# A change to a kernel

A Trainium2 kernel in raw Bass. Each change is traced through the code before it is run; then its result is given, and at the end why.

## The inputs

From the reference program:

~~~python
D_MODEL = 1024
BATCH = 1
SEQ = 256
DEPTH = 2
GRID_W = 64
CTX_LEN = 256
EPS = 1e-6
HEAD_DIM = 64
ATT_HEADS = D_MODEL // 128
ATT_KV_HEADS = ATT_HEADS // 4
ATT_GROUP = ATT_HEADS // ATT_KV_HEADS
WINDOW = 128
BLOCK = 128
ROPE_THETA = 10000.0
ATT_W = ATT_HEADS * HEAD_DIM
KV_W = ATT_KV_HEADS * HEAD_DIM
GLA_HEADS = D_MODEL // 256
GLA_DK = 64
GLA_DV = 64
GLA_LOWRANK = 16
GLA_TAU = 16.0
GLA_CHUNK = 64
GLA_KW = GLA_HEADS * GLA_DK
GLA_VW = GLA_HEADS * GLA_DV
CONV_CH = D_MODEL // 4
CONV_K = 3
MIX_W = ATT_W + GLA_VW + CONV_CH
IN_SIZES = (ATT_W, KV_W, KV_W, GLA_KW, GLA_KW, GLA_VW, GLA_VW, GLA_VW, GLA_LOWRANK, GLA_LOWRANK, CONV_CH, CONV_CH, CONV_CH)
IN_W = ATT_W + 2 * KV_W + 2 * GLA_KW + 3 * GLA_VW + 2 * GLA_LOWRANK + 3 * CONV_CH
D_FF = ((8 * D_MODEL // 3 + 127) // 128) * 128
N_EXPERTS = 8
TOP_K = 2
D_FF_EXPERT = D_FF // 2
N_DENSE = (DEPTH + 1) // 2
N_MOE = DEPTH // 2
kernel_name = 'hybrid_parallel_heads_dit_block'
F32 = jnp.float32
def setup_inputs(seed: int = 0) -> dict:
    key = jax.random.key(seed)
    ks = jax.random.split(key, 24)
    D = D_MODEL
    nrm = lambda k, shape, s: jax.random.normal(k, shape, F32) * s
    return {
        'x': nrm(ks[0], (BATCH, SEQ, D), 1.0),
        'c': nrm(ks[1], (BATCH, D), 1.0),
        'ctx': nrm(ks[2], (BATCH, CTX_LEN, D), 1.0),
        'c_ctx': nrm(ks[3], (D,), 1.0),
        'w_mod': nrm(ks[4], (DEPTH, D, 6 * D), 0.5 * D ** -0.5),
        'b_mod': nrm(ks[5], (DEPTH, 6 * D), 0.02),
        'norm1_g': 1.0 + nrm(ks[6], (DEPTH, D), 0.05),
        'norm2_g': 1.0 + nrm(ks[7], (DEPTH, D), 0.05),
        'w_in': nrm(ks[8], (DEPTH, D, IN_W), D ** -0.5),
        'w_out': nrm(ks[9], (DEPTH, MIX_W, D), MIX_W ** -0.5),
        'attn_sink': nrm(ks[10], (DEPTH, ATT_HEADS), 0.5),
        'gla_w2_f': nrm(ks[11], (DEPTH, GLA_LOWRANK, GLA_KW), GLA_LOWRANK ** -0.5),
        'gla_b_f': nrm(ks[12], (DEPTH, GLA_KW), 0.5),
        'gla_w2_b': nrm(ks[13], (DEPTH, GLA_LOWRANK, GLA_KW), GLA_LOWRANK ** -0.5),
        'gla_b_b': nrm(ks[14], (DEPTH, GLA_KW), 0.5),
        'gla_norm_g': 1.0 + nrm(ks[15], (DEPTH, GLA_DV), 0.05),
        'conv_w': nrm(ks[16], (DEPTH, CONV_K, CONV_CH), CONV_K ** -0.5),
        'ffn_w_gu': nrm(ks[17], (N_DENSE, D, 2 * D_FF), D ** -0.5),
        'ffn_w_down': nrm(ks[18], (N_DENSE, D_FF, D), D_FF ** -0.5),
        'router_w': nrm(ks[19], (N_MOE, D, N_EXPERTS), D ** -0.5),
        'expert_w_gu': nrm(ks[20], (N_MOE, N_EXPERTS, D, 2 * D_FF_EXPERT), D ** -0.5),
        'expert_w_down': nrm(ks[21], (N_MOE, N_EXPERTS, D_FF_EXPERT, D), D_FF_EXPERT ** -0.5),
        'final_norm_g': 1.0 + nrm(ks[22], (D,), 0.05),
    }
def setup_inputs(seed=0):
    import zlib
    import numpy as np
    out = dict(_drawn_inputs(seed))
    spreads = {}
    factors = {'attn_sink': 27.296, 'gla_norm_g': 3.801}
    for name, (base, spread) in spreads.items():
        noise = np.random.default_rng([zlib.crc32(name.encode()), seed]).standard_normal(out[name].shape)
        drawn = base * np.exp(spread * noise) if base else spread * noise
        out[name] = __import__('jax').numpy.asarray(drawn.astype(out[name].dtype))
    for name, factor in factors.items():
        out[name] = (out[name] * factor).astype(out[name].dtype)
    return out
~~~

## The kernel

This version passes the check below. Parts that the changes do not touch are left out, as marked.

~~~python
from contextlib import ExitStack
import numpy as np
import concourse.bass as bass
from concourse import mybir
F32 = mybir.dt.float32
F32R = mybir.dt.float32r
I32 = mybir.dt.int32
U32 = mybir.dt.uint32
ALU = mybir.AluOpType
ACT = mybir.ActivationFunctionType
AX = mybir.AxisListType
P = 128
D = 1024
KT = D // P
CTX, LAT = 256, 256
T = CTX + LAT
NTT = T // P
EPS = 1e-6
LAYERS = 2
HEADS, HD = 8, 64
AT = HEADS * HD // P
CH = 64
NCH = T // CH
GT = 2
TAU = 16.0
FM = 16
FJ = 11
HE = 5
FG = 6
NE = 8
MODT = 6 * D // P
UNIT = KT * P
DUNIT = FJ * P
R = 5
RE = 10
H = 3
PROJ, OUT, BLOCK = FM + 8, KT, 2 * FJ + KT
M0 = 16
SQ0 = 4
LA, LK, LQ, AK, SB, SC, SX, AQ = 0, 1, 3, 5, 6, 8, 10, 12
def build(nc, d, out):
    ctx = ExitStack()
    with ctx:
        def sb(name, shape, dt=F32, stack=ctx):
            return stack.enter_context(nc.sbuf_tensor(name, shape, dt))
# ... lines 46 to 48 left out
        xT = sb("xT", [P, KT, T])
        ident = sb("ident", [P, P])
        rot = sb("rot", [P, P])
        ones = sb("ones", [P, P])
        cos = sb("cos", [P, LAT])
        sin = sb("sin", [P, LAT])
        amask = sb("amask", [P, 2, P])
        gmask = sb("gmask", [P, 2, P], I32)
        reset = sb("reset", [P, T])
        iota = sb("iota", [P, NE])
# ... lines 59 to 62 left out
        b_mod = sb("b_mod", [P, LAYERS, 2 * MODT])
        norm_g = sb("norm_g", [P, LAYERS, 2, 2 * KT])
        final_g = sb("final_g", [P, KT])
        sink = sb("sink", [P, LAYERS, HEADS])
        w2 = sb("w2", [CH, LAYERS, GT * P])
        gla_b = sb("gla_b", [P, LAYERS, 2, GT])
        gla_g = sb("gla_g", [P, LAYERS])
        conv_w = sb("conv_w", [P, LAYERS, 3, 2])
        router = sb("router", [P, KT, NE])
        mod = sb("mod", [P, LAYERS, 2 * MODT])
        gain = sb("gain", [P, LAYERS, 2, 2 * KT])
# ... lines 74 to 78 left out
        negsink = sb("negsink", [P, LAYERS, HEADS])
# ... lines 80 to 129 left out
        before = sb("before", [P, P], F32, region)
# ... lines 131 to 151 left out
        vt = sb("vt", [P, NTT, 384], F32, region)
# ... lines 153 to 170 left out
        ps = ctx.enter_context(nc.psum_tensor("ps", [P, 8, 512], F32))
        def sem(name):
            return ctx.enter_context(nc.semaphore(name))
        def sems(name, n):
            return [sem(f"{name}{i}") for i in range(n)]
# ... lines 176 to 182 left out
        modT_done = sem("modT_done")
        mod_out = sem("mod_out")
# ... lines 185 to 191 stand in the diff
        sq_added = sem("sq_added")
        sumsq_done = sem("sumsq_done")
        xn_ready = sem("xn_ready")
        rs_ready = sem("rs_ready")
        hf_ready = sem("hf_ready")
        hhi_done = sem("hhi_done")
# ... lines 198 to 204 stand in the diff
        abs_done = sems("abs_done", LAYERS)
        sp_ready = sems("sp_ready", LAYERS)
# ... lines 207 to 216 left out
        o_done = sems("o_done", LAYERS)
        o_out = sems("o_out", LAYERS)
# ... lines 219 to 225 stand in the diff
        s_done = sems("s_done", LAYERS)
        negm_ready = sems("negm_ready", LAYERS)
# ... lines 228 to 280 left out
        def pairs(n0, n1):
            return [("mod", n // (MODT // 2), n % (MODT // 2) * 2 + h) for n in range(n0, n1) for h in range(2)]
        START_PAIRS, GLA_PAIRS = M0 // 2, [8, 16]
        PROJ_STAGE = [[("fm", l, m) for m in range(5)] + [("tv", l, i) for i in range(4)]
                      + [("fm", l, m) for m in range(5, 10)] + [("tg", l, i) for i in range(4)]
                      + [("fm", l, m) for m in range(10, FM)] for l in range(LAYERS)]
        PROJ_PAIR = {}
        for n in range(H - 1, PROJ):
            if START_PAIRS + len(PROJ_PAIR) < MODT // 2:
                PROJ_PAIR[n] = START_PAIRS + len(PROJ_PAIR)
        assert len(PROJ_PAIR) == MODT // 2 - START_PAIRS
        PAIR_GLA = [MODT // 2, MODT // 2 + GLA_PAIRS[0]]
# ... lines 293 to 301 stand in the diff
        late0 = pairs(PAIR_GLA[0], PAIR_GLA[1]) + outs[0][H:]
        stream0 = pairs(0, START_PAIRS // 2) + proj0 + late0
        stream1 = PROJ_STAGE[1] + outs[1][:H] + pairs(PAIR_GLA[1], MODT) + outs[1][H:]
        stream = stream0 + [("ffn", 0, r) for r in range(2 * BLOCK)] + stream1 + [("expert", 1, r) for r in range(RE)]
        assert OUT - H == R
        weights = [p for p, unit in enumerate(stream) if unit[0] != "mod"]
        def place(w):
            return weights[w]
        def mod_landed(l, q):
            unit = ("mod", l, q)
# ... lines 312 to 316 left out
        EARLY_USES = len(early) // R
        assert len(early) % R == 0
# ... lines 319 to 328 stand in the diff
                return d["w_tv"][l, n], 768
            if kind == "tg":
                return d["w_tg"][l, n], UNIT
            return d["w_out"][l, n], UNIT
        def cols_of(w):
            unit = stream[weights[w]] if w < len(weights) else None
            return source(unit)[1] if unit and unit[0] not in ("ffn", "expert") else UNIT
# ... lines 336 to 354 left out
        def expert_src(base, r):
            if r >= 20:
                return d["w_gu"][1][bass.ds(base + r, 1)].rearrange("a p n -> (a p) n")
            half, pair = r % 4 // 2, r % 2
# ... lines 359 to 377 left out
        def _(sp):
            def load(p, src, n):
                sp.dma_start(raw[:, p % R, 0:n], src).then_inc(landed[p % R], 16)
            def load_unit(p):
                if p >= R:
                    kind, l, n = stream[p - R]
                    if kind == "mod":
                        sp.wait_ge(mod_used, (l * MODT + n) // 2 + 1)
                    else:
                        sp.wait_ge(lo_ready, weights.index(p - R) + 1)
                load(p, *source(stream[p]))
            def ffn(l, v0, blocks):
                for i in range(blocks):
                    for r in range(BLOCK):
                        src, n = block_unit(l, i, r)
                        sp.wait_ge(lo_ready, i * BLOCK + (v0 + r - R + 1))
                        slot = place(i * BLOCK + v0 + r) % R
                        sp.dma_start(raw[:, slot, 0:n], src).then_inc(landed[slot], 16)
            def load_early(e):
                if e >= R:
# ... lines 398 to 403 stand in the diff
                else:
                    load_unit(stream.index(unit))
# ... lines 406 to 410 left out
            for r in range(RE):
                if r < R:
                    sp.wait_ge(lo_ready, V_FFN[1] + r - R + 1)
                elif r == R:
                    sp.wait_ge(htm_done, 2)
                sp.dma_start(expert_dst(r), expert_src(0, r)).then_inc(expert_landed(r)[0], 16)
            sp.wait_ge(passes_ready, 1)
            rounds = sp.value_load(passes[0:1, 1:2], min_val=1, max_val=2)
            def following(b, e, last):
                for r in range(BLOCK):
                    q = (r + RE) % BLOCK
                    if r + RE < BLOCK and q >= 2 * FJ:
                        src, n = block_unit(1, e, q)
                        dst = expert_ring(r)[:, 0:n]
                    else:
                        src = expert_src(e * 2 * FJ if q == r + RE else 0 if last else e * 2 * FJ + 2 * FJ, q)
                        dst = expert_dst(q)
                    sp.wait_ge(lo_ready, b * (NE * BLOCK) + e * BLOCK + (V_FFN[1] + r + 1))
                    sp.dma_start(dst, src).then_inc(expert_landed(r)[0], 16)
# ... lines 430 to 433 left out
            for r in range(R):
                arrived, count = expert_landed(r)
                sp.wait_ge(arrived, rounds * (16 * NE * BLOCK // RE) + 16 * count)
            for k in range(KT):
                sp.wait_ge(out_ready, k + 1)
                if k == KT - 1:
                    for r in range(RE - R):
                        sp.wait_ge(landed2[r], rounds * (16 * NE * BLOCK // RE) + 16 * EARLY_USES + 16)
                sp.dma_start(out[:, k, :], outT[:, k, :]).then_inc(stored, 16)
            sp.wait_ge(stored, 16 * KT)
# ... lines 444 to 446 left out
        def low(v):
            r = (v - V_FFN[1]) % HE if v >= V_FFN[1] else 0
            return xlo[:, r - H, :] if r >= H else wlo[:, (V_FFN[1] + r if v >= V_FFN[1] else v) % H, :]
        def split_hi(act, v, cols, i=None):
            src, arrived, count, per_block = landed_in(v)
            if i is None:
                act.wait_ge(arrived, 16 * count)
                if H <= v < V_FFN[1] + H:
                    act.wait_ge(split_used, v - H + 1)
            else:
                act.wait_ge(arrived, i * (16 * per_block) + 16 * count)
                act.wait_ge(split_used, i * BLOCK + (v - (HE if v >= V_FFN[1] else H) + 1))
            nc.scalar.activation(high(v)[:, 0:cols], src[:, 0:cols], ACT.Copy).then_inc(hi_ready, 1)
        def split_lo(dve, v, cols, i=None):
            dve.wait_ge(hi_ready, v + 1 if i is None else i * BLOCK + (v + 1))
            nc.vector.tensor_tensor(low(v)[:, 0:cols], landed_in(v)[0][:, 0:cols],
# ... lines 463 to 470 stand in the diff
                eng.wait_ge(down_out[0], 1 + KT + k + 1)
            else:
                eng.wait_ge(x_last, k + 1)
        def MOD_BANK(g):
            g_gla = MODT // 4 - 1
            return 6 if M0 // 4 <= g < g_gla else 5
        def projected(eng, l):
            eng.wait_ge(split_used, V_PROJ[l] + PROJ)
# ... lines 479 to 498 left out
        def gla_pairs(l, n):
            first = 0 if l == 0 else 1
# ... lines 501 to 505 left out
        def _(pe):
            def mod_pair(n):
                g, half = n // 2, n % 2
                if half:
                    mod_turns(g)
                elif g:
                    pe.wait_ge(modrow_out, g)
                else:
                    pe.wait_ge(c_done, 1)
                    pe.wait_ge(init_done, 1)
                units = [mod_landed(n // (MODT // 2), n % (MODT // 2) * 2 + h) for h in range(2)]
                for _w, arrived, count in units:
                    pe.wait_ge(arrived, 16 * count)
                for kk in range(4):
                    mm = nc.tensor.matmul(ps[32 * kk:32 * kk + 2, 7, :], c_act[:, 4 * half + kk, :],
                                          units[kk // 2][0][:, kk % 2 * 512:kk % 2 * 512 + 512],
                                          start=(half == 0), stop=(half == 1))
                mm.then_inc(mod_used, 1)
            turned = [0]
            def mod_turns(n):
                for g in range(turned[0], n):
                    pe.wait_ge(modrow_out, g + 1)
# ... lines 528 to 534 stand in the diff
                    mm.then_inc(modT_done, 1)
                turned[0] = n
            def three(outp, whs, wls, xh, xl, first, last):
                nc.tensor.matmul(outp, whs, xh, start=first, stop=False)
                nc.tensor.matmul(outp, whs, xl, start=False, stop=False)
                return nc.tensor.matmul(outp, wls, xh, start=False, stop=last)
            def fm_tile(v, outp, xh, xl, nk, ready=None, order=None):
                s = v % H
                order = order or list(range(nk))
                for n, k in enumerate(order):
                    if ready:
                        ready(k)
                    mm = three(outp, whi[:, s, k * P:(k + 1) * P], wlo[:, s, k * P:(k + 1) * P],
                               xh(k), xl(k), n == 0, n == nk - 1)
# ... lines 549 to 556 stand in the diff
                        mm = three(outp, whi[:, s, k * P:(k + 1) * P], wlo[:, s, k * P:(k + 1) * P],
                                   xh(k), xl(k), k == 0, k == KT - 1)
                        if k == KT - 1:
                            mm.then_inc(split_used, 1)
# ... lines 561 to 571 left out
            def projection(l):
                def fm(v, f):
                    c0 = q_col(l) if f not in (LA, LK, LK + 1, AK) else 0
                    pe.wait_ge(lo_ready, v + 1)
                    if SX <= f - 2 < AQ:
                        pe.wait_ge(cx_out[l], f - 2 - SX + 1)
                    elif f >= 2:
                        pe.wait_ge(fm_out[l], f - 1 - (AQ - SX if f - 2 >= AQ else 0))
# ... lines 580 to 586 stand in the diff
                def tm(v, i, n, t0):
                    pe.wait_ge(lo_ready, v + 1)
                    s = v % H
                    for kk in range(2):
                        k = 2 * i + kk
                        for t in range(t0, NTT):
# ... lines 593 to 599 left out
                for n, (kind, _l, m) in enumerate(PROJ_STAGE[l]):
                    v = V_PROJ[l] + n
                    if kind == "fm":
# ... lines 603 to 608 stand in the diff
                                    nc.tensor.matmul(ps[:, 2 + 2 * dr + p, :],
                                                     w2[32 * dr:32 * dr + 32, l, p * P:(p + 1) * P],
                                                     la[32 * dr:32 * dr + 32, :], start=True, stop=True
                                                     ).then_inc(z_done[l], 1)
                            if l == 0:
                                mod_turns(PAIR_GLA[0] // 2 - 1)
                                pe.wait_ge(mod_out, PAIR_GLA[0] // 2 - 1)
                                pe.wait_ge(modrow_out, PAIR_GLA[0] // 2)
                            turn_pairs(l, 0)
                        elif m > AQ:
                            pe.wait_ge(fm_out[l], m - 2)
                            turn_pairs(l, m - AQ)
                    elif kind == "tv":
# ... lines 622 to 628 stand in the diff
            def turn_pairs(l, j):
                if j >= 2:
                    pe.wait_ge(rope_ready[l], j - 1)
                src = aq[:, j - 1, CTX:T] if j else ak[:, CTX:T]
                nc.tensor.matmul(ps[:, 6 + j % 2, 0:LAT], rot[:, :], src, start=True, stop=True
                                 ).then_inc(rot_done[l], 1)
            def gla(l):
# ... lines 636 to 639 left out
                for dr in range(2):
                    if dr == 0:
                        pe.wait_ge(fm_out[l], 14)
                    if dr:
                        pe.wait_ge(mod_out, turned[0])
                    pe.wait_ge(e_used[l], 4 * dr + 1)
                    if dr:
                        pe.wait_ge(st_ready[l], 2 * NTT)
# ... lines 648 to 652 left out
                    pe.wait_ge(kt_out[l], GT * (dr + 1))
                    if dr == 0:
                        pe.wait_ge(zeroed[l], 1)
                        if l == 0:
                            pe.wait_ge(mod_out, MODT // 4 - 1)
# ... lines 658 to 712 left out
                mod_turns((PAIR_GLA[l] + GLA_PAIRS[l]) // 2)
                pe.wait_ge(o_out[l], n_o)
                pe.wait_ge(y_ready[l], 1)
                pe.wait_ge(mod_out, turned[0])
                pe.wait_ge(st_ready[l], 4 * NTT)
                for f in range(GT):
                    for n, t in enumerate(reads):
# ... lines 720 to 726 stand in the diff
                def scores(i):
                    t, j = todo[i]
                    if i >= 2:
                        pe.wait_ge(p_ready[l], 2 * (i - 1))
                    for kv in range(2):
                        rows = slice(HD * kv, HD * (kv + 1))
                        nc.tensor.matmul(ps[:, 2 * (i % 2) + kv, 0:keys(t) * P], aq[rows, j, t * P:(t + 1) * P],
                                         ak[rows, 0:keys(t) * P], start=True, stop=True).then_inc(s_done[l], 1)
                def turn(i):
                    if i == 0:
                        pe.wait_ge(mixlo[l], GT)
# ... lines 738 to 769 left out
            def out_projection(l):
# ... lines 771 to 779 left out
                for m in range(KT):
# ... lines 781 to 784 left out
                    fm_tile(v, ps[:, m % 2, c0:T], lambda k: hhi[:, k, c0:T], lambda k: hlo[:, k, c0:T],
                            KT, ready=attended if m == 0 else None, order=late).then_inc(split_used, 1)
                norm_sum(2 * l + 1)
            def ffn(l, v0, blocks):
                c0 = q_col(l)
                xh, xl = lambda k: hhi[:, k, c0:T], lambda k: hlo[:, k, c0:T]
                for i in range(blocks):
                    for j in range(FJ):
                        for part in range(2):
# ... lines 794 to 798 left out
                            if r >= 2:
                                fm_tile(v, ps[:, 2 * part + j % 2, c0:T], xh, xl, KT).then_inc(split_used, 1)
                            elif r == 1:
                                two_tiles(v0, ps[:, 0, c0:T], ps[:, 2, c0:T], xh, xl, normed(2 * l + 1))
                    for m in range(KT):
# ... lines 804 to 809 left out
                        fm_tile(v, ps[:, 4 + m % 2, c0:T], lambda k: fhi[:, k, c0:T], lambda k: flo[:, k, c0:T],
                                FJ, ready=(lambda k: pe.wait_ge(flo_ready[l], i * FJ + (k + 1))) if m == 0 else None
# ... lines 812 to 845 left out
            def experts():
# ... lines 847 to 852 left out
                with pe.Fori(0, n_pass) as i:
# ... lines 854 to 872 left out
                    for u in range(KT):
# ... lines 874 to 885 left out
                        if u == 0:
                            turn_act(i, FG - 1)
# ... lines 888 to 899 stand in the diff
            out_projection(0)
            ffn(0, V_FFN[0], 2)
# ... lines 902 to 906 left out
            for k in range(KT):
                pe.wait_ge(hlo_done, KT * 3 + k + 1)
# ... lines 909 to 938 left out
        def _(act):
            done = [0]
            def then(ins):
                done[0] += 1
                ins.then_inc(act_order, 1)
# ... lines 944 to 950 stand in the diff
                if n % 2:
                    g = n // 2
                    act.wait_ge(mod_used, n + 1)
                    if g >= 2:
                        act.wait_ge(modT_done, g - 1)
                    nc.scalar.activation(modrow[:, g % 2, :], ps[:, 7, :], ACT.Copy).then_inc(modrow_out, 1)
            def norm_squares(n, k):
                x_ready(act, n, k)
                c0 = first_col(n)
                if n < 4 and k == 0:
                    dst = rs[:, c0:T]
                else:
                    dst = sq[:, k % 2, c0:T]
                if n == 4 and k >= 2:
                    act.wait_ge(sumsq_done, 4 + k - 1)
                elif n < 4 and k >= 3:
                    act.wait_ge(sq_added, (KT - 2) * n + k - 2)
                nc.scalar.activation(dst, xT[:, k, c0:T], ACT.Square).then_inc(sq_ready, 1)
            def norm_scale(n):
                act.wait_ge(sumsq_done, n + 1 if n < 4 else 4 + KT)
# ... lines 971 to 981 stand in the diff
                        for kind, a, b in kinds_of(c0):
                            sh = 2 * (3 * KT * which + k) + kind
                            ins = nc.scalar.activation(normed_buf(k)[:, a:b], xn[:, k % 2, a:b], ACT.Identity,
# ... lines 985 to 991 stand in the diff
            def projection(l):
                c0 = q_col(l)
                for n, (kind, _l, f) in enumerate(PROJ_STAGE[l]):
                    v = V_PROJ[l] + n
                    if kind == "fm" and not SX <= f < AQ:
                        act.wait_ge(split_used, v + 1)
                        src = ps[:, f % 2, :]
                        if f == LA:
                            dst, src = la[:, :], src[0:CH, :]
                        elif f < LQ:
                            dst = lk[:, f - LK, :]
                        elif f < AK:
                            dst, src = lq[:, f - LQ, c0:T], src[:, c0:T]
                        elif f == AK:
                            dst = ak[:, :]
                        elif f < SC:
                            dst, src = s_b[:, f - SB, c0:T], src[:, c0:T]
                        elif f < SX:
                            dst, src = s_c[:, f - SC, c0:T], src[:, c0:T]
                        else:
                            dst, src = aq[:, f - AQ, c0:T], src[:, c0:T]
                        nc.scalar.activation(dst, src, ACT.Copy).then_inc(fm_out[l], 1)
# ... lines 1014 to 1028 left out
            def logits_abs(l, dr):
                for p in range(GT):
                    act.wait_ge(z_done[l], 2 * dr + p + 1)
                    nc.scalar.activation(gt1[dr][:, p, :], ps[:, 2 + 2 * dr + p, :], ACT.Abs,
                                         bias=gla_b[:, l, dr, p:p + 1]).then_inc(abs_done[l], 1)
            def softplus(l, dr):
                act.wait_ge(abs_done[l], GT * (dr + 1))
                then(nc.scalar.activation(gt1[dr], gt1[dr], ACT.Exp, scale=-1.0))
                nc.scalar.activation(gt1[dr], gt1[dr], ACT.Ln, bias=1.0).then_inc(sp_ready[l], 1)
            def key_exp(l, dr):
                act.wait_ge(d_ready[l], 2 * dr + 1)
                if dr:
                    act.wait_ge(kt_done[l], GT)
                nc.scalar.activation(gk[:, :, :], gt2[dr], ACT.Exp, scale=1.0 / TAU).then_inc(e_ready[l], 1)
                last = 0 if dr else CH - 1
# ... lines 1044 to 1054 left out
            def gla(l):
                reads = list(gla_reads(l))
                n_o = 0
                for dr in range(2):
# ... lines 1059 to 1061 left out
                    for p in range(GT):
                        act.wait_ge(kt_done[l], 2 * dr + p + 1)
                        if dr and p == 0:
                            act.wait_ge(u_done[l], NTT)
# ... lines 1066 to 1087 left out
                            ref_exps(l, 1)
                act.wait_ge(ss_ready[l], 2)
                n8 = 8 * len(reads)
# ... lines 1091 to 1097 stand in the diff
                act.wait_ge(conv_out, 2 * l + 2)
                for f in range(2):
                    nc.scalar.activation(hhi[:, AT + GT + f, c0:T], s_b[:, f, c0:T], ACT.Copy
# ... lines 1101 to 1177 left out
            def experts():
# ... lines 1179 to 1186 left out
                with act.Fori(0, n_pass) as i:
                    for r in range(BLOCK):
# ... lines 1189 to 1200 left out
                        split_hi(act, v0 + r + HE, DUNIT if 2 * FJ <= r + HE < BLOCK else UNIT, i)
# ... lines 1202 to 1210 left out
                    act.dma_start(y_rows[bass.ds(i * P, P), :], ys[:, :]).then_inc(ys_used, 16)
            act.wait_ge(c_in, 16)
# ... lines 1213 to 1229 stand in the diff
            out_projection(0)
            ffn(0, V_FFN[0], 2)
            norm_scale(2)
            nc.scalar.preload_act_table_set("silu_and_others")
            norm_hi(2)
# ... lines 1235 to 1239 left out
            for dst, name in ((slots, "slots"), (before, "before")):
                act.dma_start(dst[:], d[name]).then_inc(moe_const, 16)
# ... lines 1242 to 1259 left out
        def _(pool):
            def norm_add(n):
                c0 = first_col(n)
                for k in range(1, KT - 1):
                    pool.wait_ge(sq_ready, KT * n + k + 1)
                    if k > 1:
                        pool.wait_ge(sq_added, (KT - 2) * n + k - 1)
                    nc.gpsimd.tensor_tensor(rs[:, c0:T], rs[:, c0:T], sq[:, k % 2, c0:T], ALU.add
                                            ).then_inc(sq_added, 1)
# ... lines 1269 to 1295 left out
            def zeros(l):
                projected(pool, l)
                for n in range(2):
                    rows = slice(CH * (1 - n), CH * (2 - n))
# ... lines 1300 to 1311 stand in the diff
            norm_add(2)
            zeros(1)
# ... lines 1314 to 1319 left out
            norm_add(3)
            experts()
        @block.vector
        def _(dve):
            V = nc.vector
            done = [0]
            def then(ins):
                done[0] += 1
                ins.then_inc(dve_order, 1)
                dve.wait_ge(dve_order, done[0])
            def lo(v):
                split_lo(dve, v, cols_of(v))
# ... lines 1332 to 1338 stand in the diff
                                                                         )[:, :, 0:2, :], AX.X, ALU.add))
                    V.tensor_tensor(mod[:, l, 8 * m:8 * m + 8], modsum[:, g % 2, :], b_mod[:, l, 8 * m:8 * m + 8],
                                    ALU.add).then_inc(mod_out, 1)
                taken[0] = max(taken[0], n)
            def mod_step(n):
                if n % 2:
                    mods_in(n // 2)
            def make_gain(l, which):
# ... lines 1347 to 1356 stand in the diff
                        V.tensor_tensor(xn[:, k % 2, c0:T], xT[:, k, c0:T], rs[:, c0:T], ALU.mult
                                        ).then_inc(xn_ready, 1)
                    if k >= 2:
                        dve.wait_ge(hhi_done, KT * n + k - 1)
                        V.tensor_tensor(hlo[:, k - 2, c0:T], normed_buf(k - 2)[:, c0:T],
                                        hhi[:, k - 2, c0:T].bitcast(F32), ALU.subtract).then_inc(hlo_done, 1)
            def projection(l):
                c0 = q_col(l)
                for n, (kind, _l, f) in enumerate(PROJ_STAGE[l]):
                    v = V_PROJ[l] + n
# ... lines 1367 to 1373 stand in the diff
                        dve.wait_ge(fm_out[l], SC + g + 1)
                        if g == 0:
                            then(V.memset(cx[:, :, :, :], 0.0))
                        s0 = c0 // CTX
                        V.tensor_tensor(cx[:, g, s0:2, 1:LAT + 1],
                                        ps[:, f % 2, c0:T].rearrange("p (s n) -> p s n", n=LAT),
                                        s_c[:, g, c0:T].rearrange("p (s n) -> p s n", n=LAT),
                                        ALU.mult).then_inc(cx_out[l], 1)
                    lo(v + H)
                    if l == 0 and n in PROJ_PAIR:
                        mod_step(PROJ_PAIR[n])
                    if kind == "fm" and f > AQ:
                        rope(l, f - AQ - 1)
                    if kind == "fm" and AQ <= f < AQ + 2:
                        conv(l, f - AQ)
# ... lines 1389 to 1394 stand in the diff
                        logits_min(l, 0)
                        log_decay(l, 0)
                    if kind == "fm" and f == AQ + 2:
                        decayed_keys(l, 0)
                    if kind == "fm" and f == AQ + 3:
                        ref_keys(l, 0)
            def rope(l, n):
                dst = aq[:, n - 1, CTX:T] if n else ak[:, CTX:T]
                turned = rs[:, n % 2 * LAT:(n % 2 + 1) * LAT]
                dve.wait_ge(rot_done[l], n + 1)
                V.tensor_tensor(turned, ps[:, 6 + n % 2, 0:LAT], sin[:, :], ALU.mult)
                then(V.tensor_tensor(dst, dst, cos[:, :], ALU.mult))
                V.tensor_tensor(dst, dst, turned, ALU.add).then_inc(rope_ready[l], 1)
# ... lines 1408 to 1419 left out
            def log_decay(l, dr):
# ... lines 1421 to 1430 left out
                last = 0 if dr else CH - 1
# ... lines 1432 to 1434 left out
            def decayed_keys(l, dr):
                dve.wait_ge(e_ready[l], 4 * dr + 1)
                V.tensor_tensor(gk[:, :, :], gk[:, :, :], lk[:, :, :], ALU.mult).then_inc(e_used[l], 1)
# ... lines 1438 to 1441 left out
            def ref_keys(l, dr):
                dve.wait_ge(e_ready[l], 4 * dr + 3)
                V.tensor_tensor(gkp[:, :, :], gt2[dr], lk[:, :, :], ALU.mult).then_inc(e_used[l], 1)
# ... lines 1445 to 1463 left out
            def outputs_gated(l, dr):
# ... lines 1465 to 1470 left out
                V.tensor_reduce(gss[:, 0:8 * n].rearrange("p (t d h) -> p t d h", d=2, h=4)[:, :, dr, :],
                                sqv.rearrange("p t (h n) -> p t h n", n=CH), AX.X, ALU.add).then_inc(ss_ready[l], 1)
                then(V.tensor_tensor(o, o, gate[:, reads[0]:NTT, 256 * dr:256 * (dr + 1)], ALU.mult))
            def gla(l):
# ... lines 1475 to 1532 left out
                V.tensor_tensor(yv, o4[:, :, 0:256], o4[:, :, 256:512], ALU.add).then_inc(y_ready[l], 1)
            def attention(l):
# ... lines 1535 to 1553 left out
                for i in range(len(todo) + 5):
# ... lines 1555 to 1573 left out
                    if 1 <= i <= len(todo):
# ... lines 1575 to 1579 left out
                        for kv, ready in ((0, pn_ready[l]), (1, pn2_ready)):
                            V.tensor_scalar(prob[:, (i - 1) % 2, kv, 0:n], prob[:, (i - 1) % 2, kv, 0:n],
                                            rden[:, c - 2 + kv:c - 1 + kv], None, ALU.mult
                                            ).then_inc(ready, 1)
                    if i >= AT + 3 and (i - 3) % AT == 0:
                        tail((i - 3) // AT - 1)
            def out_projection(l):
                v0 = V_OUT[l]
                c0 = q_col(l)
                dve.wait_ge(mod_out, (PAIR_GLA[l] + GLA_PAIRS[l]) // 2)
# ... lines 1590 to 1602 left out
            def ffn(l, v0, blocks):
                c0 = q_col(l)
                dve.sem_inc(down_out[l], 1)
                for i in range(blocks):
                    for r in range(BLOCK):
                        if r < 2 * FJ and r % 2 == 1:
# ... lines 1609 to 1613 left out
                            V.tensor_tensor(hf[:, j % 2, c0:T], ps[:, 2 + j % 2, c0:T], sg[:, j % 2, c0:T],
                                            ALU.mult).then_inc(fh_ready[l], 1)
# ... lines 1616 to 1664 left out
            def experts():
# ... lines 1666 to 1674 left out
                with dve.Fori(0, n_pass) as i:
                    for r in range(BLOCK):
# ... lines 1677 to 1689 left out
                        split_lo(dve, v0 + r + HE, DUNIT if 2 * FJ <= r + HE < BLOCK else UNIT, i)
# ... lines 1691 to 1697 left out
                            slots_lo(i + 1)
                row_weights()
# ... lines 1700 to 1716 stand in the diff
            out_projection(0)
            ffn(0, V_FFN[0], 2)
            dve.wait_ge(down_out[0], 1 + 2 * KT)
            norm_apply(2)
# ... lines 1721 to 1725 left out
            then(V.tensor_reduce(slot_f[:, 0, 0, 0:1], before[:, :], AX.X, ALU.add))
            for t in range(2):
                V.tensor_scalar(tok[:, t:t + 1], slot_f[:, 0, 0, 0:1], -1.0, float(P - 1 + t * P), ALU.mult, ALU.add
# ... lines 1729 to 1740 left out
            V.tensor_tensor(sel[:, :, :], sel[:, :, :], sel0[:, :, :], ALU.add).then_inc(sel_ready, 1)
# ... lines 1742 to 1756 left out
            V.tensor_scalar(passes[:, 3:4], count[:, 2:3], 16.0, 16.0, ALU.mult, ALU.add).then_inc(passes_ready, 1)
            then(V.scalar_tensor_tensor(sel0[:, :, :], ps[:, 6, 0:2 * NE].rearrange("p (t e) -> p t e", t=2), 1.0,
                                        sel[:, :, :], ALU.add, ALU.mult))
            for b in range(2):
                then(V.tensor_scalar(posx[:, :, b * NE:(b + 1) * NE], sel0[:, :, :], -1.0 - P * b, None, ALU.add))
            experts()
            for m in range(KT):
                g = 2 * (5 * KT + m) + 1
                dve.wait_ge(sum_done, m // 2 + 1)
                V.scalar_tensor_tensor(xT[:, m, CTX:T], ps[:, m // 2, (m % 2) * LAT:(m % 2 + 1) * LAT],
                                       mod[:, 1, g:g + 1], xT[:, m, CTX:T], ALU.mult, ALU.add).then_inc(x_last, 1)
            dve.wait_ge(rs_ready, 4 + 1)
            for k in range(KT):
# ... lines 1770 to 1776 stand in the diff
    return [(n, locals_[n]) for n in CONST_NAMES]
def _constants():
    p = np.arange(P)
    f32 = np.float32
    rot = np.zeros((P, P), f32)
    for m in range(P):
        if m % HD < HD // 2:
            rot[m + HD // 2, m] = -1.0
        else:
            rot[m - HD // 2, m] = 1.0
# ... lines 1787 to 1792 left out
    amask = np.stack([np.where(k <= q, 0.0, -1e30), np.where(q <= k, 0.0, -1e30)], 1).astype(f32)
    s, t = p[:, None], p[None, :]
    same = s // CH == t // CH
    gmask = np.stack([same & (s <= t), same & (s >= t)], 1).astype(np.int32)
    reset = np.broadcast_to((np.arange(T) % CH != 0).astype(f32), (P, T))
    return dict(slots=np.broadcast_to(np.arange(P, dtype=f32), (P, P)), before=(s < t).astype(f32),
                ident=np.eye(P, dtype=f32), rot=rot, cos=np.cos(ang), sin=np.sin(ang), amask=amask, gmask=gmask,
                reset=reset, iota=np.broadcast_to(np.arange(NE, dtype=f32), (P, NE)))
# ... lines 1801 to 1803 left out
def _layout(a):
# ... lines 1805 to 1818 left out
    fm, tv, tg, wo, w2 = [], [], [], [], []
# ... lines 1820 to 1826 left out
        for dst, c in ((tv, np.r_[640:768, 1280:1536]), (tg, np.r_[1536:2048])):
# ... lines 1828 to 1838 left out
    o["gla_g"] = np.stack([np.tile(f["gla_norm_g"][l], 2) for l in range(LAYERS)], 1)
# ... lines 1840 to 1867 left out
~~~

## The check

Each version is built for the chip and then run in the instruction-level simulator with its race detector on. The run must end, and the outputs must be finite and agree with the reference within bounds. A version can fail by a data race, a semaphore race, a deadlock, NaN or inf, wrong values, a read of memory that it has not written, or a refusal by the build. The simulator fills memory that was never written with NaN and refuses most reads of bytes that still belong to an earlier tile.

## Change 1, to the kernel above

~~~diff
--- before.py
+++ after.py
@@ -185,7 +185,8 @@
         c_done = sem("c_done")
         const_in = sem("const_in")
         ident_in = sem("ident_in")
-        x_in = sem("x_in")
+        x_in = sems("x_in", 2)
+        gain_ready = sem("gain_ready")
         c_in = sem("c_in")
         init_done = sem("init_done")
         sq_ready = sem("sq_ready")
@@ -198,7 +199,7 @@
         hlo_done = sem("hlo_done")
         fm_out = sems("fm_out", LAYERS)
         cx_out = sems("cx_out", LAYERS)
-        v_out = sems("v_out", LAYERS)
+        v_out = sem("v_out")
         g_out = sems("g_out", LAYERS)
         conv_out = sem("conv_out")
         z_done = sems("z_done", LAYERS)
@@ -219,7 +220,7 @@
         ss_ready = sems("ss_ready", LAYERS)
         grs_ready = sems("grs_ready", LAYERS)
         y_ready = sems("y_ready", LAYERS)
-        yT_done = sems("yT_done", LAYERS)
+        yT_done = sem("yT_done")
         mixhi = sems("mixhi", LAYERS)
         mixlo = sems("mixlo", LAYERS)
         rot_done = sems("rot_done", LAYERS)
@@ -293,9 +294,11 @@
         outs = [[("out", l, m) for m in range(OUT)] for l in range(LAYERS)]
         early = pairs(START_PAIRS // 2, MODT // 2)
         proj0 = PROJ_STAGE[0] + outs[0][:H]
-        ordered0 = pairs(0, START_PAIRS)
+        ordered0 = pairs(0, START_PAIRS // 2)
         for n, unit in enumerate(proj0):
             ordered0.append(unit)
+            if n == 1:
+                ordered0 += pairs(START_PAIRS // 2, START_PAIRS)
             if n - R in PROJ_PAIR:
                 ordered0 += pairs(PROJ_PAIR[n - R], PROJ_PAIR[n - R] + 1)
         assert set(early) <= set(ordered0)
@@ -319,10 +322,12 @@
         V_PROJ = [0, PROJ + OUT + 2 * BLOCK]
         V_OUT = [PROJ, V_PROJ[1] + PROJ]
         V_FFN = [PROJ + OUT, V_OUT[1] + OUT]
+        def mod_group(l, m):
+            return (0, 2, 1, 3)[m] if l == 0 and m < 4 else m
         def source(unit):
             kind, l, n = unit
             if kind == "mod":
-                return d["w_mod"][l, n], UNIT
+                return d["w_mod"][l, 4 * mod_group(l, n // 4) + n % 4], UNIT
             if kind == "fm":
                 return d["w_fm"][l, n], UNIT
             if kind == "tv":
@@ -398,6 +403,9 @@
                     kind, l, n = early[e - R]
                     sp.wait_ge(mod_used, (l * MODT + n) // 2 + 1)
                 sp.dma_start(mraw[:, e % R, :], source(early[e])[0]).then_inc(landed2[e % R], 16)
+            for half in range(2):
+                ks = slice(half * (KT // 2), (half + 1) * (KT // 2))
+                sp.dma_start(xT[:, ks, :], d["x"][:, ks, :]).then_inc(x_in[half], 16)
             for unit in ordered0:
                 if unit in early:
                     load_early(early.index(unit))
@@ -463,8 +471,8 @@
                                     high(v)[:, 0:cols].bitcast(F32), ALU.subtract).then_inc(lo_ready, 1)
         def x_ready(eng, n, k):
             if n == 0:
-                if k == 0:
-                    eng.wait_ge(x_in, 16)
+                if k % (KT // 2) == 0:
+                    eng.wait_ge(x_in[k // (KT // 2)], 16)
             elif n in (1, 3):
                 eng.wait_ge(x_mixed[n // 2], k + 1)
             elif n == 2:
@@ -528,7 +536,7 @@
                     if g:
                         pe.wait_ge(mod_out, g)
                     else:
-                        pe.wait_ge(ident_in, 16)
+                        pe.wait_ge(ident_in, 48)
                     for m in range(4):
                         mm = nc.tensor.transpose(ps[:, MOD_BANK(g), m * P:(m + 1) * P],
                                                  modrow[:, g % 2, m * P:(m + 1) * P], ident[:, :])
@@ -549,8 +557,15 @@
                 return mm
             def normed(n):
                 return lambda k: pe.wait_ge(hlo_done, KT * n + k + 1)
-            def two_tiles(v, out0, out1, xh, xl, ready):
+            def start_mods(k):
+                if 1 <= k <= START_PAIRS // 2 - 1:
+                    mod_pair(START_PAIRS // 2 + k)
+                if k == START_PAIRS // 2 - 1:
+                    mod_turns(M0 // 4)
+            def two_tiles(v, out0, out1, xh, xl, ready, between=None):
                 for k in range(KT):
+                    if k and between:
+                        between(k - 1)
                     ready(k)
                     for n, outp in enumerate((out0, out1)):
                         s = (v + n) % H
@@ -580,7 +595,7 @@
                     if f == LK:
                         pe.wait_ge(lo_ready, v)
                         two_tiles(v - 1, ps[:, 0, :], ps[:, 1, :], lambda k: hhi[:, k, :], lambda k: hlo[:, k, :],
-                                  normed(2 * l))
+                                  normed(2 * l), None if l else start_mods)
                     else:
                         fm_tile(v, ps[:, f % 2, c0:T], lambda k: hhi[:, k, c0:T], lambda k: hlo[:, k, c0:T],
                                 KT).then_inc(split_used, 1)
@@ -603,6 +618,8 @@
                         if m != LA:
                             fm(v, m)
                         if m == AQ:
+                            if l == 0:
+                                pe.wait_ge(const_in, 16 * N_CONST)
                             pe.wait_ge(g_out[l], len(list(gla_reads(l))))
                             for dr in range(2):
                                 for p in range(GT):
@@ -622,7 +639,7 @@
                         tm(v, m, 384, 0)
                     else:
                         if m == 0:
-                            pe.wait_ge(v_out[l], NTT)
+                            pe.wait_ge(v_out, NTT * (l + 1))
                         tm(v, m, 512, 2 if l else 0)
                     if l == 0 and n in PROJ_PAIR:
                         mod_pair(PROJ_PAIR[n])
@@ -720,7 +737,7 @@
                         mm = nc.tensor.transpose(ps[:, 4 + f, t * P:(t + 1) * P],
                                                  gb[:, n // 2, (n % 2) * 256 + f * P:(n % 2) * 256 + (f + 1) * P],
                                                  ident[:, :])
-                    mm.then_inc(yT_done[l], 1)
+                    mm.then_inc(yT_done, 1)
             def attention(l):
                 todo = steps(l)
                 pe.wait_ge(rope_ready[l], AT + 1)
@@ -888,12 +905,12 @@
                         if u == 1:
                             gather(i + 1)
                 rows_back()
-            for n in range(START_PAIRS):
+            for n in range(START_PAIRS // 2):
                 mod_pair(n)
-                if n == START_PAIRS - 2:
+                if n == 1:
                     norm_sum(0)
-            mod_turns(M0 // 4)
-            pe.wait_ge(const_in, 16 * N_CONST)
+            mod_turns(START_PAIRS // 4)
+            mod_pair(START_PAIRS // 2)
             projection(0)
             gla(0)
             attention(0)
@@ -944,7 +961,6 @@
                 act.wait_ge(act_order, done[0])
             act.dma_start(c_raw[:, :], d["c"]).then_inc(c_in, 16)
             act.dma_start(ident[:, :], d["ident"]).then_inc(ident_in, 16)
-            act.dma_start(xT[:, :, :], d["x"]).then_inc(x_in, 16)
             def hi(v):
                 split_hi(act, v, cols_of(v))
             def mod_rows(n):
@@ -971,11 +987,11 @@
                 c0 = first_col(n)
                 then(nc.scalar.activation(rs[:, c0:T], ps[:, 6, c0:T], ACT.Ln, bias=epsc[:, 0:1], scale=1.0 / D))
                 nc.scalar.activation(rs[:, c0:T], rs[:, c0:T], ACT.Exp, scale=-0.5).then_inc(rs_ready, 1)
-            def norm_hi(n):
+            def norm_hi(n, k0=0, k1=KT):
                 c0 = first_col(n)
                 l, which = n // 2, n % 2
-                for k in range(KT + 1):
-                    if k < KT:
+                for k in range(k0, k1 + 1):
+                    if k < k1:
                         act.wait_ge(xn_ready, KT * n + k + 1)
                         if k >= 4:
                             act.wait_ge(hlo_done, KT * n + k - 3)
@@ -985,7 +1001,7 @@
                                                        bias=mod[:, l, sh:sh + 1],
                                                        scale=gain[:, l, which, 2 * k + kind:2 * k + kind + 1])
                         ins.then_inc(hf_ready, 1)
-                    if k:
+                    if k > k0:
                         act.wait_ge(hf_ready, KT * n + k)
                         nc.scalar.activation(hhi[:, k - 1, c0:T], normed_buf(k - 1)[:, c0:T], ACT.Copy
                                              ).then_inc(hhi_done, 1)
@@ -1091,7 +1107,7 @@
                 then(nc.scalar.activation(gss[:, 0:n8], gss[:, 0:n8], ACT.Ln, bias=epsc[:, 0:1], scale=1.0 / CH))
                 nc.scalar.activation(gss[:, 0:n8], gss[:, 0:n8], ACT.Exp, scale=-0.5).then_inc(grs_ready[l], 1)
                 c0 = q_col(l)
-                act.wait_ge(yT_done[l], GT)
+                act.wait_ge(yT_done, GT * (l + 1))
                 for f in range(GT):
                     nc.scalar.activation(hhi[:, AT + f, c0:T], ps[:, 4 + f, c0:T], ACT.Copy,
                                          scale=gla_g[:, l:l + 1]).then_inc(mixhi[l], 1)
@@ -1213,17 +1229,22 @@
             nc.scalar.activation(c_act[:, :, :], c_raw[:, :].rearrange("p (k j) -> p k j", j=2), ACT.Silu
                                  ).then_inc(c_done, 1)
             act.wait_ge(init_done, 1)
-            for n in range(START_PAIRS):
-                mod_rows(n)
-                if n < KT // 2:
-                    norm_squares(0, 2 * n)
-                    norm_squares(0, 2 * n + 1)
-            for v in range(H):
-                hi(v)
+            for k in range(KT):
+                norm_squares(0, k)
+            mod_rows(1)
             nc.scalar.preload_act_table_set("natural_log_exp_and_others")
             norm_scale(0)
             nc.scalar.preload_act_table_set("silu_and_others")
-            norm_hi(0)
+            mod_rows(3)
+            hi(0)
+            hi(1)
+            act.wait_ge(gain_ready, 1)
+            norm_hi(0, 0, KT // 2)
+            mod_rows(5)
+            mod_rows(7)
+            hi(2)
+            act.wait_ge(gain_ready, 2)
+            norm_hi(0, KT // 2, KT)
             projection(0)
             gla(0)
             attention(0)
@@ -1300,12 +1321,12 @@
                     for buf in (gqp[rows, n, :, :], gqb[rows, n, :, :], gkt[rows, :, n, :]):
                         ins = nc.gpsimd.memset(buf, 0.0)
                 ins.then_inc(zeroed[l], 1)
+            norm_add(0)
+            pool.wait_ge(hlo_done, KT)
             for name, dst in CONSTS(locals_=dict(
-                    rot=rot, cos=cos, sin=sin, amask=amask, gmask=gmask, reset=reset, iota=iota, b_mod=b_mod,
-                    norm_g=norm_g, final_g=final_g, sink=sink, w2=w2, gla_b=gla_b, gla_g=gla_g, conv_w=conv_w,
+                    rot=rot, cos=cos, sin=sin, amask=amask, gmask=gmask, reset=reset, iota=iota, final_g=final_g, sink=sink, w2=w2, gla_b=gla_b, gla_g=gla_g, conv_w=conv_w,
                     router=router)):
                 pool.dma_start(dst[:], d[name]).then_inc(const_in, 16)
-            norm_add(0)
             zeros(0)
             norm_add(1)
             ffn(0, 2)
@@ -1332,7 +1353,8 @@
             taken = [0]
             def mods_in(n):
                 for g in range(taken[0], n):
-                    l, m = g // (MODT // 4), g % (MODT // 4)
+                    l = g // (MODT // 4)
+                    m = mod_group(l, g % (MODT // 4))
                     dve.wait_ge(modT_done, g + 1)
                     then(V.tensor_reduce(modsum[:, g % 2, :].rearrange("p (m j) -> p m j", j=2),
                                          ps[:, MOD_BANK(g), :].rearrange("p (m s n) -> p m n s", m=4, s=4
@@ -1347,10 +1369,15 @@
                 m0 = 2 * (KT + 3 * KT * which)
                 then(V.scalar_tensor_tensor(gain[:, l, which, :], mod[:, l, m0:m0 + 2 * KT], 1.0,
                                             norm_g[:, l, which, :], ALU.add, ALU.mult))
-            def norm_apply(n):
+            def gain_half(l, which, half):
+                m0, c = 2 * (KT + 3 * KT * which) + half * KT, slice(half * KT, (half + 1) * KT)
+                V.scalar_tensor_tensor(gain[:, l, which, c], mod[:, l, m0:m0 + KT], 1.0, norm_g[:, l, which, c],
+                                       ALU.add, ALU.mult).then_inc(gain_ready, 1)
+            def norm_apply(n, first=0, last=KT + 2):
                 c0 = first_col(n)
-                dve.wait_ge(rs_ready, n + 1)
-                for k in range(KT + 2):
+                if first == 0:
+                    dve.wait_ge(rs_ready, n + 1)
+                for k in range(first, last):
                     if k < KT:
                         if k >= 2:
                             dve.wait_ge(hf_ready, KT * n + k - 1)
@@ -1367,7 +1394,7 @@
                     if kind == "tv" and f == 3:
                         dve.wait_ge(split_used, v + 1)
                         for t in range(NTT):
-                            V.tensor_copy(vt[:, t, :], ps[:, 2 + t, 0:384]).then_inc(v_out[l], 1)
+                            V.tensor_copy(vt[:, t, :], ps[:, 2 + t, 0:384]).then_inc(v_out, 1)
                     if kind == "fm" and SX <= f < AQ:
                         g = f - SX
                         dve.wait_ge(split_used, v + 1)
@@ -1389,6 +1416,8 @@
                     if kind == "fm" and f == AQ:
                         if l == 0:
                             dve.wait_ge(mod_used, MODT // 2)
+                            dve.wait_ge(const_in, 16 * N_CONST)
+                            then(V.tensor_scalar(negsink[:, :, :], sink[:, :, :], -1.0, None, ALU.mult))
                         then(V.memset(am[:, :, :], 0.0))
                         then(V.memset(state[:, :, 0, :], 0.0))
                     if kind == "fm" and f == AQ + 1:
@@ -1700,17 +1729,23 @@
             then(V.memset(ps[:, 7, :], 0.0))
             then(V.memset(ones[:, :], 1.0))
             V.memset(epsc[:, :], EPS).then_inc(init_done, 1)
-            dve.wait_ge(const_in, 16 * N_CONST)
-            then(V.tensor_scalar(negsink[:, :, :], sink[:, :, :], -1.0, None, ALU.mult))
-            for n in range(START_PAIRS):
-                mod_step(n)
+            for half in range(2):
+                dve.wait_ge(x_in[half], 16)
+            norm_apply(0, 0, 2)
+            dve.wait_ge(ident_in, 48)
+            mods_in(1)
+            lo(0)
+            mods_in(2)
+            dve.wait_ge(mod_out, 2)
+            gain_half(0, 0, 0)
+            lo(1)
+            norm_apply(0, 2, 6)
             mods_in(M0 // 4)
-            for v in range(H):
-                lo(v)
             dve.wait_ge(mod_out, M0 // 4)
-            make_gain(0, 0)
-            dve.wait_ge(x_in, 16)
-            norm_apply(0)
+            gain_half(0, 0, 1)
+            norm_apply(0, 6, 8)
+            lo(2)
+            norm_apply(0, 8)
             projection(0)
             gla(0)
             attention(0)
@@ -1770,7 +1805,7 @@
                 then(V.tensor_tensor(xn[:, k % 2, CTX:T], xT[:, k, CTX:T], rs[:, CTX:T], ALU.mult))
                 V.tensor_scalar(outT[:, k, :], xn[:, k % 2, CTX:T], final_g[:, k:k + 1], None,
                                 ALU.mult).then_inc(out_ready, 1)
-CONST_NAMES = ["b_mod", "norm_g", "sink", "rot", "cos", "sin", "amask", "gmask", "reset", "iota", "final_g",
+CONST_NAMES = ["sink", "rot", "cos", "sin", "amask", "gmask", "reset", "iota", "final_g",
                "w2", "gla_b", "gla_g", "conv_w", "router"]
 N_CONST = len(CONST_NAMES)
 def CONSTS(locals_):
~~~

### Trace

1. Hunks in order.
- Semaphores: `x_in` becomes two, `gain_ready` is new, and `v_out` and `yT_done` become single semaphores.
- `ordered0`: four start pairs, then proj0 units 0 and 1, then pairs 4 to 7.
- `mod_group` permutes the modulation groups of layer 0; `source` uses it.
- SP loads `xT` in two halves on `x_in[half]`; `x_ready` waits per half.
- `mod_turns`: the first wait goes from `ident_in, 16` to `ident_in, 48`.
- `start_mods` and `between` are added in `two_tiles`; `fm` passes them for l == 0.
- PE waits `const_in` at m == AQ; `v_out` and `yT_done` waits become cumulative.
- PE start: four pairs, `norm_sum(0)` after n == 1, `mod_turns(2)`, `mod_pair(4)`.
- ACT: the x DMA goes; `norm_hi` takes a range; the start is reordered.
- Pool: `norm_add(0)`, then a wait `hlo_done, KT`, then the constants, without `b_mod` and `norm_g`.
- DVE: `mods_in` uses the permutation; `gain_half` and ranged `norm_apply` are added; `negsink` moves to f == AQ; the start is reordered and waits `ident_in, 48`.
- `CONST_NAMES` drops `b_mod` and `norm_g`.

2. Numbers. M0 = 16, so START_PAIRS = 8, START_PAIRS // 2 = 4, START_PAIRS // 4 = 2 and M0 // 4 = 4. MODT = 48, R = 5, KT = 8.

3. SP order. The two `xT` DMAs carry no wait. `early` is `pairs(4, 24)`. Then `pairs(0, 4)` gives stream positions 0 to 7. Position 5 reuses slot 0 and waits `mod_used` 1; position 7 waits 2. The proj0 units at positions 8 and 9 replace positions 3 and 4 and wait `mod_used` 2 and 3. The early loads 0 to 4 have free slots; load 5 replaces early[0], n = 8, and waits `mod_used` 5. Nothing on SP blocks before `mod_pair(2)` and `mod_pair(4)` have run.

4. x halves. `x_ready(eng, 0, k)` waits `x_in[0]` at k = 0 and `x_in[1]` at k = 4. ACT calls `norm_squares(0, k)` for k = 0 to 7 in order, so each half is waited for before its first Square. DVE waits both halves before `norm_apply(0, 0, 2)`. Each semaphore has one DMA of 16. This closes.

5. Norm squares. Is `sq[:, k % 2, ...]` overwritten while Pool still reads it? k = 3 waits `sq_added` 1, the add of k = 1. k = 7 waits 5, the add of k = 5. k = 2 goes to slot 0, unused so far because k = 0 went to `rs`. Pool adds k = 1 only after `sq_ready` 2. Pool now reaches `norm_add(0)` before its wait `hlo_done, KT`, so the squares do not depend on the constants. This closes. PE runs `norm_sum(0)` after pair 1, and ACT needs `mod_used` 2 for `mod_rows(1)`, which PE posts before it. ACT then reaches `norm_scale(0)` with `sumsq_done` 1 available. The body of `norm_sum` is left out.

6. PE start by hand. `mod_pair(0)`: g = 0, half 0, waits `c_done` and `init_done`. `mod_pair(1)`: half 1, `mod_turns(0)`, an empty loop. `norm_sum(0)`. `mod_pair(2)`: g = 1, half 0, waits `modrow_out` 1, which `mod_rows(1)` gives. `mod_pair(3)`: half 1, `mod_turns(1)`, whose loop runs g = 0: it waits `modrow_out` 1 and then `pe.wait_ge(ident_in, 48)`.

7. Who brings `ident_in` to 48? The printed increment is `act.dma_start(ident[:, :], d["ident"]).then_inc(ident_in, 16)`, which gives 16. The constant DMAs increment `const_in`. The number 48 fits three DMAs: ident, `b_mod` and `norm_g`. Their loads were removed from Pool's dictionary and from `CONST_NAMES`. Does any hunk add them again? SP adds only the `xT` pair. The ACT hunk at 944 only removes the x DMA, and the ACT start adds only compute and waits. The DVE and PE hunks add no DMA.

8. Could an unprinted line supply the other 32? Unprinted lines are the same before and after; the hunk offsets agree throughout (944 to 961, then minus one, 971 to 987; 1213 to 1229, then plus five, 1300 to 1321). Before the change `b_mod` and `norm_g` came through Pool's `CONSTS` on `const_in`, and the PE wait for the identity was exactly `ident_in, 16`. Had two more DMAs of 16 been in flight with it on that semaphore, a wait of 16 would not have proved that ident had landed: the Trainium skill's DMA page says that increments of DMAs in flight on one semaphore can fill the count between them. The passing wait therefore makes one increment of 16 only likely. `ident_in` stops at 16.

9. Consequence. PE stops inside `mod_pair(3)`, with `mod_used` at 3. ACT passes `mod_rows(1)` and `norm_scale(0)`, then `mod_rows(3)` waits `mod_used` 4 and stops. DVE runs `norm_apply(0, 0, 2)`, then stops at its own `dve.wait_ge(ident_in, 48)`. Pool finishes `norm_add(0)` and waits for `hlo_done` 8, which only DVE posts. SP stops at the early load that waits `mod_used` 5. All five engines are blocked, on every schedule.

10. Is a race met before that? DVE's first `norm_apply` trips write `xn[:, 0]` and `xn[:, 1]` after `rs_ready` 1, and ACT's last write to `rs` posts that. The k = 0 and k = 1 trips need no earlier reader of `xn`. PE writes bank 7 for the pairs, and `norm_scale` reads bank 6, so those differ. `modrow_out` 1 orders ACT's read of bank 7 before `mod_pair(2)`. DVE's memset of bank 7 precedes `init_done`, and PE waits for it. No race appears in this prefix.

11. Remaining places, briefly. `gain_half(0, 0, 0)` reads `mod` columns 16 to 23, position m = 2 in layout; `mod_group` gives group 2 at turn 1, after groups 0 and 2, so `mod_out` 2 covers it. `gain_half(0, 0, 1)` reads 24 to 31, group 3, covered by `mod_out` 4. `v_out` at `NTT * (l + 1)` and `yT_done` at `GT * (l + 1)` match their cumulative increments. `negsink` waits `const_in` first. `b_mod` and `norm_g` have no writer left, so `mods_in` and `gain_half` would read unwritten SBUF, but only beyond the waits of steps 6 and 9.

12. Weighing. Two faults share one origin: the loads of `b_mod` and `norm_g` have vanished. The unwritten read lies behind `ident_in, 48`, which is never met, so the hang comes first and does not depend on timing. The forecast is a deadlock, with PE and DVE waiting on `ident_in` at 16.

Verdict before the run: it deadlocks (chance of passing: 3 in 100).

### Result

The version deadlocked.

~~~text
DeadlockException: Deadlock detected!
simulate(): machine quiescent with 16 timeline(s) still parked — deadlock:
  The program has branches, so an instruction said to be still to come may never run.
  Core 0: DVE is stuck at I-8155 (EventSemaphore, just before kernel.py:1359): ident_in (Sem119) is 16 and must be >= 48. Everything found on this core that adds to it has run; ACT I-6321 (DMACopy, kernel.py:963) is the last in program order.
  Core 0: PE is stuck at I-992 (Matmult, kernel.py:541): ident_in (Sem119) is 16 and must be >= 48. Everything found on this core that adds to it has run; ACT I-6321 (DMACopy, kernel.py:963) is the last in program order.
  Core 0: SP is stuck at I-75 (DMACopy, kernel.py:405): mod_used (Sem
~~~

## Trying a fix

Steps 7 to 9 found this: `ident_in` stays at 16 in the message for DVE at 1359 and PE at 541; the SP line is cut. A repair must supply both missing loads. The same slip elsewhere: `conv(l, f - AQ)` precedes DVE's moved `const_in` wait, so `conv_w` is likely read too early.

~~~diff
--- before.py
+++ after.py
@@ -962,4 +962,6 @@
             act.dma_start(c_raw[:, :], d["c"]).then_inc(c_in, 16)
             act.dma_start(ident[:, :], d["ident"]).then_inc(ident_in, 16)
+            act.dma_start(b_mod[:], d["b_mod"]).then_inc(ident_in, 16)
+            act.dma_start(norm_g[:], d["norm_g"]).then_inc(ident_in, 16)
             def hi(v):
                 split_hi(act, v, cols_of(v))
@@ -1413,9 +1415,10 @@
                         rope(l, f - AQ - 1)
                     if kind == "fm" and AQ <= f < AQ + 2:
+                        if l == 0 and f == AQ:
+                            dve.wait_ge(const_in, 16 * N_CONST)
                         conv(l, f - AQ)
                     if kind == "fm" and f == AQ:
                         if l == 0:
                             dve.wait_ge(mod_used, MODT // 2)
-                            dve.wait_ge(const_in, 16 * N_CONST)
                             then(V.tensor_scalar(negsink[:, :, :], sink[:, :, :], -1.0, None, ALU.mult))
                         then(V.memset(am[:, :, :], 0.0))
~~~

Three loads bring `ident_in` to 48, and only the full count is waited for, so the identity, `b_mod` and `norm_g` have landed before `mods_in` and `gain_half`. The constants wait only for `hlo_done` 8, which is posted before `projection(0)`, so the earlier `const_in` wait closes no cycle. SBUF use is unchanged. The remaining risk is the reordered start and left-out constant readers, which the hang hid. Chance of passing: 84 in 100.

The patched version passed the check.

The run confirms that the two loads end the hang and that the reordered start completes; a chip was not tried. The patch cures the fault and keeps the change. The earlier `const_in` wait rests on the left-out body of `conv`, was not run alone and is not proven necessary; if `conv` reads no constant, it orders more than is needed. "posted before `projection(0)`" holds for DVE's call; PE is by then inside its own.

## Why change 1 failed

The deciding rule is the arithmetic of the code: a wait for at least a count ends only if the increments of that semaphore add up to it. Before the change PE asked for 16, the one increment that ACT's load of the identity gives, and `b_mod` and `norm_g` came through `const_in`, which DVE waited for in full. A chip would hang too: the Trainium skill's hang page names unsatisfiable semaphore waits as a cause (not run).

The trace in hindsight. The forecast was right, by the right cause. Steps 6 and 7 decided it.

Step 3 is false in "Nothing on SP blocks before `mod_pair(2)` and `mod_pair(4)` have run": position 5 already waits for `mod_used` 1, which `mod_pair(0)` posts. The count of the last SP stop, 5, agrees with the code.

Step 8 argued about left-out lines from hunk offsets and from the old wait of 16; the message settles that nothing else found on the core adds to `ident_in`. Step 5 left the body of `norm_sum` open.

Steps 11 and 12 passed over a likely fault. In the failing version DVE calls `conv(l, f - AQ)` at f == AQ before its first `const_in` wait, although `conv_w` is among the constants that Pool now loads late. The body of `conv` is left out, so that it reads `conv_w` there without another wait is inferred. The hang came before this point, and the patched version puts the wait first, so no run tested it.

The second fault of step 11, `b_mod` and `norm_g` without a writer, lay behind the hang and was not reached. In the patched version the same two DMAs write both buffers before the count reaches 48.

To carry over. When a change raises the count of a wait or moves increments between semaphores, list every increment of that semaphore and add them up. Confirm also that each buffer dropped from the old load list has a new DMA that writes it, and that each reader which a wait protected before it was moved later still comes after that wait or is ordered after the load in another way.
